# A change to a kernel

A Trainium2 kernel in Tile. Each change is traced through the code before it is run; then its result is given, and at the end why.

## The inputs

From the reference program:

~~~python
D_MODEL = 2048
BATCH = 1
SEQ = 512
DEPTH = 1
CHUNK = 64
GDN_HEAD_DIM = 128
GDN_WIDTH = D_MODEL // 2
GDN_HEADS = GDN_WIDTH // GDN_HEAD_DIM
SC_WIDTH = D_MODEL - GDN_WIDTH
GDN_CONV = 4
SC_CONV = 3
FFN_CONV = 3
N_MEM = 256
XATTN_HEADS = 4
XATTN_HEAD_DIM = D_MODEL // XATTN_HEADS
D_FF = ((8 * D_MODEL // 3 + 255) // 256) * 256
N_MIX_IN = 4 * GDN_WIDTH + 2 * GDN_HEADS + 3 * SC_WIDTH
EPS = 1e-6
kernel_name = 'hybrid_gdn_shortconv_memxattn_convffn'
_drawn_inputs = setup_inputs
def setup_inputs(seed: int = 0) -> dict:
    key = jax.random.key(seed)
    ks = jax.random.split(key, 24)
    L, D = DEPTH, D_MODEL
    out_scale = (3 * DEPTH) ** -0.5
    def normal(k, shape, std):
        return jax.random.normal(k, shape, jnp.float32) * std
    def gain(k, shape):
        return 1.0 + normal(k, shape, 0.02)
    dt = jnp.exp(jax.random.uniform(ks[6], (L, GDN_HEADS), jnp.float32,
                                    math.log(1e-3), math.log(1e-1)))
    return {
        'x': normal(ks[0], (BATCH, SEQ, D), 1.0),
        'mem': normal(ks[1], (BATCH, N_MEM, D), 1.0),
        'mix_norm': gain(ks[2], (L, D)),
        'w_mix_in': normal(ks[3], (L, D, N_MIX_IN), D ** -0.5),
        'gdn_conv': normal(ks[4], (L, GDN_CONV, 3 * GDN_WIDTH), GDN_CONV ** -0.5),
        'gdn_a_log': jnp.log(jax.random.uniform(ks[5], (L, GDN_HEADS), jnp.float32, 1.0, 16.0)),
        'gdn_dt_bias': dt + jnp.log(-jnp.expm1(-dt)),
        'gdn_out_norm': gain(ks[7], (L, GDN_HEAD_DIM)),
        'sc_conv': normal(ks[8], (L, SC_CONV, SC_WIDTH), SC_CONV ** -0.5),
        'w_mix_out': normal(ks[9], (L, D, D), D ** -0.5 * out_scale),
        'xattn_norm': gain(ks[10], (L, D)),
        'mem_norm': gain(ks[11], (L, D)),
        'w_xq': normal(ks[12], (L, D, D), D ** -0.5),
        'w_xk': normal(ks[13], (L, D, D), D ** -0.5),
        'w_xv': normal(ks[14], (L, D, D), D ** -0.5),
        'w_xo': normal(ks[15], (L, D, D), D ** -0.5 * out_scale),
        'ffn_norm': gain(ks[16], (L, D)),
        'w_ffn_up': normal(ks[17], (L, D, 2 * D_FF), D ** -0.5),
        'ffn_conv': normal(ks[18], (L, FFN_CONV, 2 * D_FF), FFN_CONV ** -0.5),
        'w_ffn_down': normal(ks[19], (L, D_FF, D), D_FF ** -0.5 * out_scale),
        'final_norm': gain(ks[20], (D,)),
    }
def setup_inputs(seed=0):
    import zlib
    import numpy as np
    out = dict(_drawn_inputs(seed))
    spreads = {}
    factors = {'mix_norm': 3.627,
     'gdn_out_norm': 24.706,
     'xattn_norm': 8.0,
     'mem_norm': 8.0,
     'ffn_norm': 21.286,
     'final_norm': 8.252}
    for name, (base, spread) in spreads.items():
        noise = np.random.default_rng([zlib.crc32(name.encode()), seed]).standard_normal(out[name].shape)
        drawn = base * np.exp(spread * noise) if base else spread * noise
        out[name] = __import__('jax').numpy.asarray(drawn.astype(out[name].dtype))
    for name, factor in factors.items():
        out[name] = (out[name] * factor).astype(out[name].dtype)
    return out
~~~

## The kernel

This version passes the check below. Parts that the changes do not touch are left out, as marked.

~~~python
from contextlib import ExitStack
import numpy as np
import concourse.bass as bass
import concourse.tile as tile
from concourse import mybir
from concourse._compat import with_exitstack
F32 = mybir.dt.float32
F32R = mybir.dt.float32r
AF = mybir.ActivationFunctionType
ALU = mybir.AluOpType
AX = mybir.AxisListType
P = 128
S = 512
D = 2048
KT = D // P
H = 8
NMEM = 256
XH = 4
XD = D // XH
DFF = 5632
NF = DFF // P
FC = 4
EPS = 1e-6
NEG = -1.0e30
WST = 5
WARM = 12
B = 32
NB = P // B
G = 8
CB = B // G
C_MIXN, C_XN, C_MEMN, C_FFNN, C_FINN = 0, 16, 32, 48, 64
C_GCONV = 80
C_SCONV = C_GCONV + 24 * 4
C_FCONV = C_SCONV + 8 * 3
C_GAIN = C_FCONV + 88 * 3
C_ALOG = C_GAIN + 1
C_DTB = C_ALOG + 8
NCOL = C_DTB + 8
M_ID, M_U, M_ADDU, M_STRU, M_BLK = range(5)
NMASK = 5
def masks():
    r = np.arange(P)
    row, col = r[:, None], r[None, :]
    out = np.zeros((P, NMASK, P), np.float32)
    out[:, M_ID] = row == col
    out[:, M_U] = row <= col
    out[:, M_ADDU] = np.where(row <= col, 0.0, NEG)
    out[:, M_STRU] = row < col
    out[:, M_BLK] = row // B == col // B
    return out
def identities():
    out = np.zeros((4 * NB, G, CB, B), np.float32)
    for c in range(B):
        out[:, c // CB, c % CB, c] = 1.0
    return out.reshape(P, CB, B)
@with_exitstack
def trunk(ctx: ExitStack, tc: tile.TileContext, g):
    nc = tc.nc
    cpool = ctx.enter_context(tc.tile_pool(name="cpool", bufs=1))
    tp = ctx.enter_context(tc.tile_pool(name="tp", bufs=64))
    wp = ctx.enter_context(tc.tile_pool(name="wp", bufs=3))
    sp = ctx.enter_context(tc.tile_pool(name="sp", bufs=2))
    psm = ctx.enter_context(tc.tile_pool(name="psm", bufs=3, space=bass.MemoryType.PSUM))
    psg = ctx.enter_context(tc.tile_pool(name="psg", bufs=5, space=bass.MemoryType.PSUM))
    dpool = ctx.enter_context(tc.tile_pool(name="dpool", bufs=1, space=bass.MemoryType.DRAM))
    wk_d = dpool.tile([KT, P, XH * NMEM], F32, tag="wk_d", name="wk_d")
    mo_d = dpool.tile([2 * XH, P, D], F32, tag="mo_d", name="mo_d")
    x1_d = dpool.tile([KT, P, S], F32, tag="x1_d", name="x1_d")
    nd_d = [dpool.tile([4, NB, B, B], F32, tag=f"nd_d{i}", name=f"nd_d{i}") for i in range(2)]
    xd_d = [dpool.tile([4, NB, B, B], F32, tag=f"xd_d{i}", name=f"xd_d{i}") for i in range(2)]
    y_d = dpool.tile([H, P, S], F32, tag="y_d", name="y_d")
    x2_d = dpool.tile([KT, P, S], F32, tag="x2_d", name="x2_d")
    hid_d = dpool.tile([NF, P, S], F32, tag="hid_d", name="hid_d")
    gc_d = dpool.tile([4, H, P], F32, tag="gc_d", name="gc_d")
    uid = [0]
    def nm(s):
        uid[0] += 1
        return f"{s}_{uid[0]}"
    def T(s, dt=F32):
        return tp.tile([P, S], dt, tag="t", name=nm(s))
    def PM(s="pm"):
        return psm.tile([P, S], F32, tag="pm", name=nm(s))
    def PG(s="pg"):
        return psg.tile([P, S], F32, tag="pg", name=nm(s))
    def v4(ap):
        return ap.rearrange("p (j c) -> p j c", j=4)
    def f(ap):
        return ap.bitcast(F32)
    def bc(ap, n):
        return ap.unsqueeze(2).broadcast_to([P, ap.shape[1], n])
    cols = cpool.tile([P, NCOL], F32, tag="cols", name="cols")
    nc.sync.dma_start(cols[:, :C_FFNN], g["cols"][:, :C_FFNN])
    mk = cpool.tile([P, NMASK, P], F32, tag="mk", name="mk")
    ones = cpool.tile([P, P], F32, tag="ones", name="ones")
    nc.vector.memset(ones, 1.0)
    onesr = cpool.tile([P, P], F32R, tag="onesr", name="onesr")
    nc.vector.tensor_copy(onesr, ones)
    def col(c, n=1):
        return cols[:, c : c + n]
    def mrep(i):
        return mk[:, i : i + 1, :].broadcast_to([P, 4, P])
    cst = cpool.tile([P, 4], F32, tag="cst", name="cst")
# ... lines 103 to 105 left out
    def wpiece(src):
        st = wp.tile([P, 1024], F32, tag="wst", name=nm("wst"), bufs=WST)
        shape = list(src.shape)
        stv = st
        if len(shape) == 3:
            stv = st.rearrange("p (a b) -> p a b", a=shape[1])
        nc.sync.dma_start(stv, src)
        hi = wp.tile([P, 1024], F32R, tag="whi", name=nm("whi"))
        lo = wp.tile([P, 1024], F32R, tag="wlo", name=nm("wlo"))
        nc.scalar.copy(hi, st)
        nc.vector.tensor_tensor(lo, st, f(hi), op=ALU.subtract)
        return hi, lo
    def split(t, s):
        th, tl = T(s + "h", F32R), T(s + "l", F32R)
        nc.scalar.copy(th, t)
        nc.vector.tensor_tensor(tl, t, f(th), op=ALU.subtract)
        return th, tl
    def mm3(ps, wh, wl, xh, xl, first, last):
        nc.tensor.matmul(ps, wh, xh, start=first, stop=False)
        nc.tensor.matmul(ps, wh, xl, start=False, stop=False)
        nc.tensor.matmul(ps, wl, xh, start=False, stop=last)
    def proj(src, xs, ps, kt=KT, per=8, ready=None):
        for i in range(kt // per):
            hi, lo = ready[i] if ready else wpiece(src(i))
            for k in range(per):
                kk = i * per + k
                xh, xl = xs[kk]
                mm3(ps, hi[:, k * P : (k + 1) * P], lo[:, k * P : (k + 1) * P], xh, xl, kk == 0, kk == kt - 1)
    clock = [0.0]
    chains = []
    def weave(chain, wait):
        chains.append([chain, clock[0] + wait])
    def tick(cost):
        clock[0] += cost
        for c in list(chains):
            if c[1] <= clock[0]:
                held = next(c[0], None)
                if held is None:
                    chains.remove(c)
                else:
                    clock[0] += held[0]
                    c[1] = clock[0] + held[1]
    tiles = []
# ... lines 149 to 154 left out
    def wproj(ps, xs):
        for i in range(2):
            while order and len(ahead) < 2:
                ahead.append(wpiece(g["w_mix"][order.pop(0)]))
            hi, lo = ahead.pop(0)
            for k in range(8):
                kk = i * 8 + k
                mm3(ps, hi[:, k * P : (k + 1) * P], lo[:, k * P : (k + 1) * P], *xs[kk], kk == 0, kk == KT - 1)
                tick(0.65)
    def rsqrt(ms, ps, scale, bias):
        n = ms.shape[1]
        def tmp(s2):
            if n >= 256:
                return T(s2)[:, :n]
            return sp.tile([P, n], F32, tag=f"rs{n}{s2}", name=nm(s2))
# ... lines 170 to 177 left out
    def rstd(ps, ms):
        nc.vector.tensor_scalar(ms, ps, 1.0 / D, EPS, op0=ALU.mult, op1=ALU.add)
        return rsqrt(ms, ps, 1.0 / D, cst[:, 0:1])
    def rstd_rows(accs):
        n = accs[0].shape[1]
        ps = PM("psn")[:, :n]
        for i, acc in enumerate(accs):
            nc.tensor.matmul(ps, ones, acc, start=i == 0, stop=i == len(accs) - 1)
        return rstd(ps, T("ms")[:, :n])
    def add_squares(acc, x, first):
        if first:
            nc.scalar.activation(acc, x, AF.Square)
        else:
            sq = T("sq")[:, : x.shape[1]]
            nc.scalar.activation(sq, x, AF.Square)
            nc.gpsimd.tensor_tensor(acc, acc, sq, op=ALU.add)
    macc = cpool.tile([P, S], F32, tag="macc", name="macc")
    mws = []
    m2s = [T("mem") for _ in range(KT // 2)]
    def load_mem(i):
        nc.sync.dma_start(m2s[i].rearrange("p (k m) -> p k m", k=2), g["mem"][2 * i : 2 * i + 2].rearrange("k p m -> p k m"))
    def mem_parts(i):
        mh, ml = T("mwh", F32R), T("mwl", F32R)
        for k in range(2):
            sl = slice(k * NMEM, (k + 1) * NMEM)
            c = col(C_MEMN + 2 * i + k)
            nc.scalar.activation(mh[:, sl], m2s[i][:, sl], AF.Identity, scale=c)
            nc.vector.scalar_tensor_tensor(ml[:, sl], m2s[i][:, sl], c, f(mh)[:, sl], op0=ALU.mult, op1=ALU.subtract)
            mws.append((mh[:, sl], ml[:, sl]))
    early, eraw = {}, {}
    def early_load(m):
        for q in range(2):
            eraw[q, m] = T("ew")
            nc.sync.dma_start(eraw[q, m], g["w_xk"][q, m // 2][:, m % 2 * S : (m % 2 + 1) * S])
    def early_parts(m):
        for q in range(2):
            early[q, m] = split(eraw[q, m], "ew")
    warm = PM("warm")
    for _ in range(WARM):
        nc.tensor.matmul(v4(warm), onesr, onesr.unsqueeze(1).broadcast_to([P, 4, P]), start=True, stop=True)
    with tc.manual_schedule(engines={mybir.EngineType.Activation, mybir.EngineType.DVE, mybir.EngineType.SP}):
        for m in range(4):
            load_mem(2 * m)
            early_load(m)
            load_mem(2 * m + 1)
        nc.sync.dma_start(cols[:, C_FFNN:], g["cols"][:, C_FFNN:])
        for m in range(4):
            mem_parts(2 * m)
            early_parts(m)
            mem_parts(2 * m + 1)
        add_squares(macc, m2s[0], True)
        na = cpool.tile([P, H], F32, tag="na", name="na")
        nc.scalar.activation(na, col(C_ALOG, 8), AF.Exp)
        hgain = cpool.tile([P, 1], F32, tag="hgain", name="hgain")
        nc.vector.tensor_scalar(hgain, col(C_GAIN), 0.5, None, op0=ALU.mult)
    rmem = cpool.tile([P, 2, NMEM], F32, tag="rmem", name="rmem")
    def mem_norm():
        rmem_t = rstd_rows([macc[:, :NMEM], macc[:, NMEM:]])
        for k in range(2):
            nc.vector.tensor_copy(rmem[:, k, :], rmem_t)
    def mem_proj(w, begin=False):
        out, held = [], []
        for n2 in range(KT // 2):
            if begin and n2 == 0:
                ps = [PG("psk")[:, :NMEM] for _ in range(2)]
                for i in range(2):
                    for k in range(8):
                        for q in range(2):
                            hi, lo = early[q, 2 * i + k // 4]
                            c = slice(k % 4 * P, (k % 4 + 1) * P)
                            mm3(ps[q], hi[:, c], lo[:, c], *mws[8 * i + k], i == 0 and k == 0, i == 1 and k == 7)
                for i in range(1, KT // 2):
                    add_squares(macc, m2s[i], False)
            else:
                bank = (PG if begin else PM)("psk")
                ps = [bank[:, q * NMEM : (q + 1) * NMEM] for q in range(2)]
                for q in range(2):
                    proj(lambda i: w[2 * n2 + q, i], mws, ps[q])
            held.append(ps)
            if begin and n2 < 2:
                continue
            if begin and n2 == 2:
                mem_norm()
            for ps in held:
                t = T("kt")
                for q in range(2):
                    nc.vector.tensor_tensor(t[:, q * NMEM : (q + 1) * NMEM], ps[q], rmem[:, q], op=ALU.mult)
                th, tl = T("kth", F32R), T("ktl", F32R)
                nc.scalar.copy(th, t)
                nc.vector.tensor_tensor(tl, t, f(th), op=ALU.subtract)
                for q in range(2):
                    out.append((th[:, q * NMEM : (q + 1) * NMEM], tl[:, q * NMEM : (q + 1) * NMEM]))
            held = []
        return out
    with tc.manual_schedule(engines={mybir.EngineType.PE}):
        kts = mem_proj(g["w_xk"], True)
    nc.vector.tensor_copy(mk[:, 0, 0:1], f(kts[0][0])[:, 0:1])
    nc.sync.dma_start(mk, g["masks"])
    ident = mk[:, M_ID, :]
    idb = cpool.tile([P, CB, B], F32, tag="idb", name="idb")
    nc.vector.tensor_copy(idb[:, 0, 0:1], f(kts[0][0])[:, 0:1])
    nc.sync.dma_start(idb, g["idb"])
    xacc = cpool.tile([P, S], F32, tag="xacc", name="xacc")
    xts = []
    def load_x():
        if len(xts) < KT:
            xts.append(T("x0"))
            nc.gpsimd.dma_start(xts[-1], g["x"][len(xts) - 1])
    for i in range(3):
        load_x()
    for i in range(KT):
        load_x()
        add_squares(xacc, xts[i], i == 0)
        wkt = [T("wka"), T("wkb")]
        for q in range(2):
            hi, lo = wpiece(g["w_xq"][i, q])
            ps = PG("pswk")
            for hh in range(2):
                for k in range(4):
                    kk = (2 * q + hh) * 4 + k
                    kl = hh * 4 + k
                    mm3(ps[:, hh * NMEM : (hh + 1) * NMEM], hi[:, kl * P : (kl + 1) * P], lo[:, kl * P : (kl + 1) * P], kts[kk][0], kts[kk][1], k == 0, k == 3)
            nc.scalar.activation(wkt[q], ps, AF.Identity, scale=col(C_XN + i))
            nc.scalar.dma_start(wk_d[i][:, q * S : (q + 1) * S], wkt[q])
    vts = mem_proj(g["w_xv"])
    NG = 2 * H
    wba = T("wba")[:, : KT * NG].rearrange("p (k n) -> p k n", k=KT)
    nc.sync.dma_start(wba, g["w_ba"])
    wb = T("wbs", F32R).rearrange("p (k n) -> p k n", k=KT)
    nc.scalar.copy(wb[:, :, 0:NG], wba)
    nc.vector.tensor_tensor(wb[:, :, NG:], wba, f(wb[:, :, 0:NG]), op=ALU.subtract)
    r0 = rstd_rows([xacc])
    hs = []
    with tc.manual_schedule(engines={mybir.EngineType.PE}):
        for hd in range(XH):
            for ng in range(4):
                while len(hs) < min(KT, (hd * 4 + ng + 1) * KT // 13 + 1):
                    i = len(hs)
                    nc.vector.scalar_tensor_tensor(xts[i], xts[i], col(C_MIXN + i), r0, op0=ALU.mult, op1=ALU.mult)
                    hs.append(split(xts[i], "h"))
                pss = [PG("psmo") for _ in range(2)]
                for q in range(2):
                    hi, lo = wpiece(g["w_xo"][hd, ng, q])
                    for mt in range(2):
                        for k in range(2):
                            kk = q * 2 + k
                            vh, vl = vts[hd * 4 + kk]
                            msl = slice(mt * P, (mt + 1) * P)
                            wsl = slice(k * S, (k + 1) * S)
                            nc.tensor.matmul(pss[mt], vh[:, msl], hi[:, wsl], start=kk == 0, stop=False)
                            nc.tensor.matmul(pss[mt], vh[:, msl], lo[:, wsl], start=False, stop=False)
                            nc.tensor.matmul(pss[mt], vl[:, msl], hi[:, wsl], start=False, stop=kk == 3)
                for mt in range(2):
                    mt_t = T("mo")
                    nc.scalar.copy(mt_t, pss[mt])
                    nc.scalar.dma_start(mo_d[2 * hd + mt][:, ng * S : (ng + 1) * S], mt_t)
        psba = PM("psba")
        for k in range(KT):
            nc.tensor.matmul(psba[: 2 * NG], wb[:, k], hs[k][0], start=k == 0, stop=False)
            nc.tensor.matmul(psba[:NG], wb[:, k, 0:NG], hs[k][1], start=False, stop=k == KT - 1)
    def C32(s):
        return cpool.tile([P, 4, H], F32, tag=s, name=s)
    def rep4(ap):
        return ap.unsqueeze(1).broadcast_to([P, 4, H])
    beta, gr, tmp1 = C32("beta"), C32("gr"), C32("tmp1")
    gc, gl, kd, egl = C32("gc"), C32("gl"), C32("kd"), C32("egl")
    def gates(ps):
        rows = T("rows")[: 4 * H]
        nc.scalar.copy(rows, ps[: 4 * H])
        yield 0, 1.5
        pst = PG("psbt")
        for j in range(4):
            nc.tensor.transpose(pst[:, j * 4 * H : (j + 1) * 4 * H], rows[:, j * P : (j + 1) * P], ident[: 4 * H, : 4 * H])
        bat2 = cpool.tile([P, 4, 4 * H], F32, tag="bat2", name="bat2")
        nc.vector.tensor_copy(bat2, pst[:, : 16 * H].rearrange("p (j n) -> p j n", j=4))
        bat = cpool.tile([P, 4, 2 * H], F32, tag="bat", name="bat")
        nc.vector.tensor_tensor(bat, bat2[:, :, : 2 * H], bat2[:, :, 2 * H :], op=ALU.add)
        nc.scalar.activation(beta, bat[:, :, 0:8], AF.Exp, scale=-1.0)
        nc.vector.tensor_scalar(beta, beta, 1.0, None, op0=ALU.add)
        nc.vector.reciprocal(beta, beta)
        nc.vector.tensor_tensor(gr, bat[:, :, 8:16], rep4(col(C_DTB, 8)), op=ALU.add)
        nc.vector.scalar_tensor_tensor(tmp1, gr, -1.0, gr, op0=ALU.mult, op1=ALU.max)
        nc.scalar.activation(tmp1, tmp1, AF.Exp, scale=-1.0)
        nc.scalar.activation(tmp1, tmp1, AF.Ln, bias=1.0)
        nc.vector.scalar_tensor_tensor(gr, gr, 0.0, tmp1, op0=ALU.max, op1=ALU.add)
        nc.vector.scalar_tensor_tensor(gr, gr, -1.0, rep4(na), op0=ALU.mult, op1=ALU.mult)
        yield 0.9, 8.0
        psc = PG("psgc")
        gr2 = gr.rearrange("p j h -> p (j h)")
        nc.tensor.matmul(psc[:, 0:32], mk[:, M_U, :], gr2, start=True, stop=True)
        nc.tensor.matmul(psc[:, 32:64], ones, gr2, start=True, stop=True)
        nc.vector.tensor_copy(gc.rearrange("p j h -> p (j h)"), psc[:, 0:32])
        nc.vector.tensor_copy(gl.rearrange("p j h -> p (j h)"), psc[:, 32:64])
        nc.vector.tensor_tensor(kd, gl, gc, op=ALU.subtract)
        nc.scalar.activation(kd, kd, AF.Exp)
        nc.scalar.activation(egl, gl, AF.Exp)
        yield 0.9, 1.5
        psg_t = PG("psgt")
        nc.tensor.transpose(psg_t[0:32, 0:P], gc.rearrange("p j h -> p (j h)"), ident)
        gct = cpool.tile([32, P], F32, tag="gct", name="gct")
        nc.scalar.copy(gct, psg_t[0:32, 0:P])
        nc.gpsimd.dma_start(gc_d.rearrange("j h c -> (j h) c"), gct)
        yield 0.2, 0
    weave(gates(psba), 0)
    def conv(ps, acc, c, taps):
        nc.scalar.activation(acc, ps, AF.Identity, scale=col(c + taps - 1))
        for i in range(1, taps):
            nc.vector.scalar_tensor_tensor(acc[:, i:], ps[:, : S - i], col(c + taps - 1 - i), acc[:, i:], op0=ALU.mult, op1=ALU.add)
    ys = [None] * KT
    def qkvz(h):
        out = []
        for t in range(3):
            ps = PM("psq")
            wproj(ps, hs)
            acc = T("cv")
            conv(ps, acc, C_GCONV + (t * 8 + h) * 4, 4)
            th = T("th")
            nc.scalar.activation(th, acc, AF.Tanh, scale=0.5)
            nc.vector.scalar_tensor_tensor(acc, th, 1.0, acc, op0=ALU.add, op1=ALU.mult)
            out.append(acc)
            if t == (0 if h else 2):
                gb = T("gb")
                nc.gpsimd.dma_start(v4(gb), gc_d[:, h, :].unsqueeze(0).broadcast_to([P, 4, P]))
        z = T("z")
        weave(delta(h, *out, z, gb), 6.0)
        ps = PM("psz")
        wproj(ps, hs)
        nc.scalar.activation(z, ps, AF.Tanh, scale=0.5)
        nc.vector.scalar_tensor_tensor(z, z, 1.0, ps, op0=ALU.add, op1=ALU.mult)
    def four(ps, lhs, rhs):
        for j in range(4):
            nc.tensor.matmul(v4(ps)[:, j], lhs(j), rhs(j), start=True, stop=True)
    def delta(h, q, k, v, z, gb):
        q4, k4, v4_ = v4(q), v4(k), v4(v)
        dt = T("dt")
        for j in range(4):
            nc.vector.scalar_tensor_tensor(v4(dt)[:, j], v4(gb)[:, j], gc[:, j, h : h + 1], mk[:, M_ADDU, :], op0=ALU.subtract, op1=ALU.add)
        nc.scalar.activation(dt, dt, AF.Exp)
        qd, ke = T("qd"), gb
        nc.scalar.activation(ke, gb, AF.Exp)
        nc.gpsimd.tensor_tensor(qd, ke, q, op=ALU.mult)
        nc.gpsimd.tensor_tensor(ke, ke, k, op=ALU.mult)
        dts = T("dts")
        nc.gpsimd.tensor_tensor(v4(dts), v4(dt), mrep(M_STRU), op=ALU.mult)
        pst = PG("pskt")
        for j in range(4):
            nc.tensor.transpose(v4(pst)[:, j], k4[:, j], ident)
        psk = PG("pskk")
        four(psk, lambda j: k4[:, j], lambda j: k4[:, j])
        yield 1.4, 2.5
        ss = sp.tile([P, 4], F32, tag="ss", name=nm("ss"))
        junk = T("junk")
        for j in range(4):
            nc.scalar.activation(v4(junk)[:, j], v4(pst)[:, j], AF.Square, accum_out=ss[:, j : j + 1])
        nc.vector.tensor_scalar(ss, ss, 4.0 * EPS, None, op0=ALU.add)
        bk = sp.tile([P, 4], F32, tag="bk", name=nm("bk"))
        nc.vector.reciprocal(bk, ss)
        nc.vector.tensor_tensor(bk, bk, beta[:, :, h], op=ALU.mult)
        nk = sp.tile([P, 4], F32, tag="nk", name=nm("nk"))
        nc.scalar.activation(nk, ss, AF.Ln, scale=0.25)
        nc.scalar.activation(nk, nk, AF.Exp, scale=0.5)
        kx = T("kx")
        nc.vector.tensor_tensor(v4(kx), v4(pst), bc(kd[:, :, h], P), op=ALU.mult)
        nt = T("nt")
        for j in range(4):
            nc.vector.scalar_tensor_tensor(v4(nt)[:, j], v4(psk)[:, j], bk[:, j : j + 1], v4(dts)[:, j], op0=ALU.mult, op1=ALU.mult)
        psq = PG("pskq")
        four(psq, lambda j: k4[:, j], lambda j: q4[:, j])
        psv = PG("psvt")
        for j in range(4):
            nc.tensor.transpose(v4(psv)[:, j], v4_[:, j], ident)
        nc.vector.tensor_tensor(dt, psq, dt, op=ALU.mult)
        at = dt
        nc.vector.tensor_tensor(v4(v), v4(psv), bc(nk, P), op=ALU.mult)
        yield 1.4, 2.5
        nd = T("nd")
        nc.vector.tensor_tensor(v4(nd), v4(nt), mrep(M_BLK), op=ALU.mult)
        ndc = T("ndc")[:, : 4 * B].rearrange("p (j c) -> p j c", j=4)
        nc.vector.tensor_reduce(ndc, v4(nd).rearrange("p j (b c) -> p j c b", c=B), axis=AX.X, op=ALU.add)
        nc.sync.dma_start(nd_d[h % 2].rearrange("j b r c -> (b r) j c"), ndc)
        ab = []
        for i in range(2):
            t = T("ab")
            src = nd_d[h % 2][:, :, i * B // 2 : (i + 1) * B // 2, :].rearrange("j b r c -> (j b) (r c)")
            nc.sync.dma_start(t, src.unsqueeze(1).broadcast_to([4 * NB, G, B * B // 2]))
            ab.append(t.rearrange("p (r c) -> p r c", c=B))
        x = T("xb")[:, : CB * B].rearrange("p (c r) -> p c r", c=CB)
        nc.gpsimd.tensor_copy(x, idb)
        tm = T("tm")
        yield 0, 12.0
        for m in range(B - 1):
            r = B - 1 - m
            t = tm[:, : r * CB].rearrange("p (c i) -> p c i", c=CB)
            am = ab[m // (B // 2)][:, m % (B // 2), m + 1 :].unsqueeze(1).broadcast_to([P, CB, r])
            nc.vector.tensor_tensor(t, am, x[:, :, m : m + 1].broadcast_to([P, CB, r]), op=ALU.mult)
            nc.vector.tensor_tensor(x[:, :, m + 1 :], x[:, :, m + 1 :], t, op=ALU.subtract)
            if m % 3 == 2:
                yield 0, 2.5
        nc.sync.dma_start(xd_d[h % 2].rearrange("j b (g c) r -> (j b g) c r", g=G), x)
        xd = T("xd")[:, : 4 * B].rearrange("p (j r) -> p j r", j=4)
        nc.sync.dma_start(xd, xd_d[h % 2].rearrange("j b c r -> (b c) j r"))
        pt = T("pt")
        blk = mk[:, M_BLK, :].rearrange("p (b c) -> p b c", c=B).unsqueeze(1).broadcast_to([P, 4, NB, B])
        nc.vector.tensor_tensor(v4(pt).rearrange("p j (b c) -> p j b c", c=B), xd.unsqueeze(2).broadcast_to([P, 4, NB, B]), blk, op=ALU.mult)
        yield 0, 17.5
        psa = PG("psa")
        for j in range(4):
            nc.tensor.transpose(v4(psa)[:, j], v4(pt)[:, j], ident)
        bt = T("bt")
        nc.scalar.copy(bt, psa)
        yield 0.5, 8.0
        for s in (32, 64):
            pairs = [(slice(2 * i * s, (2 * i + 1) * s), slice((2 * i + 1) * s, (2 * i + 2) * s)) for i in range(P // (2 * s))]
            ps1 = PG("ps1")
            ww = T("ww")
            for ev, od in pairs:
                for j in range(4):
                    nc.tensor.matmul(v4(ps1)[od, j, ev], v4(nt)[ev, j, od], v4(bt)[ev, j, ev], start=True, stop=True)
                nc.scalar.copy(v4(ww)[od, :, ev], v4(ps1)[od, :, ev])
            yield 0.5, 4.0
            ps2 = PG("ps2")
            for ev, od in pairs:
                for j in range(4):
                    nc.tensor.matmul(v4(ps2)[ev, j, od], v4(ww)[od, j, ev], v4(pt)[od, j, od], start=True, stop=True)
            if s == 32:
                ev, od = pairs[0]
                for j in range(4):
                    nc.tensor.matmul(v4(ps2)[od, j, ev], v4(pt)[od, j, od], v4(ww)[od, j, ev], start=True, stop=True)
                nc.vector.tensor_tensor(v4(bt)[od, :, ev], v4(bt)[od, :, ev], v4(ps2)[od, :, ev], op=ALU.subtract)
            for ev, od in pairs:
                nc.vector.tensor_tensor(v4(pt)[ev, :, od], v4(pt)[ev, :, od], v4(ps2)[ev, :, od], op=ALU.subtract)
            yield 0.7, 4.0
        pso = PG("pso")
        st = None
        for j in range(4):
            r = v4(v)[:, j]
            if j:
                pr = PG("pr")
                nc.tensor.matmul(pr[:, :P], v4(ke)[:, j], st, start=True, stop=True)
                nc.vector.tensor_tensor(r, r, pr[:, :P], op=ALU.subtract)
                yield 0.3, 2.0
            pv = PG("pv")
            nc.tensor.matmul(pv[:, :P], v4(pt)[:, j], r, start=True, stop=True)
            vn = sp.tile([P, P], F32, tag="vn", name=nm("vn"))
            nc.scalar.activation(vn, pv[:, :P], AF.Identity, scale=bk[:, j : j + 1])
            yield 0.3, 1.8
            if j:
                nc.tensor.matmul(v4(pso)[:, j], st, v4(qd)[:, j], start=True, stop=False)
            nc.tensor.matmul(v4(pso)[:, j], vn, v4(at)[:, j], start=j == 0, stop=True)
            if j < 3:
                pss = PG("pss")
                nc.tensor.matmul(pss[:, :P], v4(kx)[:, j], vn, start=True, stop=True)
                sn = sp.tile([P, P], F32, tag="st", name=nm("st"))
                if j:
                    nc.vector.scalar_tensor_tensor(sn, st, egl[:, j, h : h + 1], pss[:, :P], op0=ALU.mult, op1=ALU.add)
                else:
                    nc.vector.tensor_copy(sn, pss[:, :P])
                st = sn
            yield 0.6, 2.5
        s1 = T("s1")
        nc.scalar.activation(q, q, AF.Square, scale=0.128)
        nc.scalar.activation(s1, pso, AF.Square)
        nc.gpsimd.tensor_tensor(s1, s1, q, op=ALU.add)
        sh, sl = split(s1, "sn")
        yield 0, 9.0
        psn = PG("psn")
        nc.tensor.matmul(psn, onesr, sh, start=True, stop=False)
        nc.tensor.matmul(psn, onesr, sl, start=False, stop=True)
        nc.scalar.activation(s1, psn, AF.Ln, bias=cst[:, 1:2], scale=1.0 / P)
        nc.scalar.activation(s1, s1, AF.Exp, scale=-0.5)
        y = T("y")
        nc.vector.scalar_tensor_tensor(y, pso, hgain, s1, op0=ALU.mult, op1=ALU.mult)
        nc.gpsimd.tensor_tensor(y, y, z, op=ALU.mult)
        nc.sync.dma_start(y_d[h], y)
        yield 0.5, 0
    for h in range(H):
        qkvz(h)
    for i in range(8):
        for t in (1, 2, 0):
            ps = PM("pssc")
            wproj(ps, hs)
            if t == 1:
                cg = T("cg")
                nc.scalar.copy(cg, ps)
            elif t == 2:
                nc.vector.tensor_tensor(cg, ps, cg, op=ALU.mult)
                y = T("ysc")
                c = C_SCONV + 3 * i
                nc.scalar.activation(y, cg, AF.Identity, scale=col(c + 2))
                for a in (1, 2):
                    nc.vector.scalar_tensor_tensor(y[:, a:], cg[:, : S - a], col(c + 2 - a), y[:, a:], op0=ALU.mult, op1=ALU.add)
            else:
                nc.vector.tensor_tensor(y, ps, y, op=ALU.mult)
        ys[8 + i] = y
    while chains:
        tick(1.0)
    for h in range(H):
        ys[h] = T("yg")
        nc.sync.dma_start(ys[h], y_d[h])
    yp = [split(y, "yp") for y in ys]
    acc1 = cpool.tile([P, S], F32, tag="macc", name="acc1")
    x1p = []
    for n in range(KT):
        ps = PM("psx1")
        proj(lambda i: g["w_mo"][n, i], yp, ps)
        x0 = T("x0r")
        nc.sync.dma_start(x0, g["x"][n])
        nc.vector.tensor_tensor(x0, ps, x0, op=ALU.add)
        nc.sync.dma_start(x1_d[n], x0)
        add_squares(acc1, x0, n == 0)
        x1p.append(split(x0, "x1"))
    rs1 = cpool.tile([P, 4], F32, tag="rs1", name="rs1")
    nrs = cpool.tile([P, 4], F32, tag="nrs", name="nrs")
    def att_norm():
        psr = PG("psr")
        for j in range(4):
            nc.tensor.matmul(psr[:, j : j + 1], acc1[:, j * P : (j + 1) * P], ones[:, 0:1], start=True, stop=True)
        ms4 = cpool.tile([P, 4], F32, tag="ms4", name="ms4")
        nc.vector.tensor_scalar(rs1, rstd(psr[:, 0:4], ms4), XD**-0.5, None, op0=ALU.mult)
        nc.vector.tensor_scalar(nrs, rs1, -1.0, None, op0=ALU.mult)
    pth = [T("pth", F32R) for _ in range(8)]
    ptl = [T("ptl", F32R) for _ in range(8)]
    probs = []
    def turn():
        while probs:
            j, gq, pr = probs.pop(0)
            pt4 = PG("ppt")
            for a in range(4):
                nc.tensor.transpose(v4(pt4)[:, a], v4(pr)[:, a], ident)
            for a in range(4):
                dst = slice(j * P, (j + 1) * P)
                nc.scalar.copy(pth[4 * gq + a][:, dst], v4(pt4)[:, a])
                nc.vector.tensor_tensor(ptl[4 * gq + a][:, dst], v4(pt4)[:, a], f(pth[4 * gq + a])[:, dst], op=ALU.subtract)
    for half in range(2):
        for gq in range(2):
            pss = [(PG if gq else PM)("pss") for _ in range(2)]
            for kp in range(KT // 2):
                hi, lo = wpiece(wk_d[2 * kp : 2 * kp + 2, :, gq * S : (gq + 1) * S].rearrange("k p m -> p k m"))
                for tq in range(2):
                    tsl = slice((2 * half + tq) * P, (2 * half + tq + 1) * P)
                    for k in range(2):
                        kk = 2 * kp + k
                        xh, xl = x1p[kk]
                        wsl = slice(k * S, (k + 1) * S)
                        nc.tensor.matmul(pss[tq], xh[:, tsl], hi[:, wsl], start=kk == 0, stop=False)
                        nc.tensor.matmul(pss[tq], xh[:, tsl], lo[:, wsl], start=False, stop=False)
                        nc.tensor.matmul(pss[tq], xl[:, tsl], hi[:, wsl], start=False, stop=kk == KT - 1)
            turn()
            if half == 0 and gq == 0:
                att_norm()
            for tq in range(2):
                j = 2 * half + tq
                s3 = pss[tq].rearrange("p (h m) -> p h m", h=2)
                mx = sp.tile([P, 2], F32, tag="mx", name=nm("mx"))
                nc.vector.tensor_reduce(mx, s3, axis=AX.X, op=ALU.max)
                nc.vector.tensor_scalar(mx, mx, nrs[:, j : j + 1], None, op0=ALU.mult)
                pr = T("pr")
                p3 = pr.rearrange("p (h m) -> p h m", h=2)
                sm = sp.tile([P, 2], F32, tag="sm", name=nm("sm"))
                for hh in range(2):
                    nc.scalar.activation(p3[:, hh], s3[:, hh], AF.Exp, bias=mx[:, hh : hh + 1], scale=rs1[:, j : j + 1], accum_out=sm[:, hh : hh + 1])
                nc.vector.reciprocal(sm, sm)
                nc.vector.tensor_tensor(p3, p3, bc(sm, NMEM), op=ALU.mult)
                probs.append((j, gq, pr))
    pp = list(zip(pth, ptl))
    acc2 = cpool.tile([P, S], F32, tag="xacc", name="acc2")
    S2 = S // 2
    LO, HI = slice(0, S2), slice(S2, S)
    HK = KT // 2
    x2s, x2w = [], []
    order2 = [(i % 2) * HK + i // 2 for i in range(KT)]
    def out_piece():
        n = order2[len(x2w)]
        x2w.append(wpiece(mo_d[:, :, n * P : (n + 1) * P].rearrange("k p n -> p k n")))
    def out_proj(part):
        if part == 0:
            x2s.append(PM("psx2"))
        ps, (hi, lo) = x2s[-1], x2w[len(x2s) - 1]
        for k in range(4 * part, 4 * part + 4):
            mm3(ps, hi[:, k * P : (k + 1) * P], lo[:, k * P : (k + 1) * P], *pp[k], k == 0, k == 7)
    xop = {r: [] for r in (1, 2, 3, 4, 5, 6, 7)}
    spool = ctx.enter_context(ExitStack())
    tb = spool.enter_context(tc.tile_pool(name="tb", bufs=7))
    def TB(s, dt=F32):
        return tb.tile([P, S], dt, tag="tb", name=nm(s))
    b11 = []
    def up_prepare(k, xa, xb):
        tt = nc.vector.tensor_tensor
        tc_, td = TB("tc"), TB("td")
        tt(tc_[:, LO], xa[:, HI], xa[:, LO], op=ALU.subtract)
        tt(tc_[:, HI], xb[:, HI], tc_[:, LO], op=ALU.subtract)
        tt(td[:, LO], xa[:, HI], xb[:, HI], op=ALU.subtract)
        tt(td[:, HI], xb[:, LO], tc_[:, HI], op=ALU.subtract)
        if k % 2 == 0:
            b11[:] = [T("b11h", F32R), T("b11l", F32R)]
        sl = HI if k % 2 else LO
        bh, bl = b11
        nc.scalar.copy(bh[:, sl], xa[:, LO])
        tt(bl[:, sl], xa[:, LO], f(bh)[:, sl], op=ALU.subtract)
        xop[1].append((bh[:, sl], bl[:, sl]))
        for t, left, right in ((xb, 2, 3), (tc_, 5, 6), (td, 7, 4)):
            th, tl = split(t, "xo")
            xop[left].append((th[:, LO], tl[:, LO]))
            xop[right].append((th[:, HI], tl[:, HI]))
    tt = nc.vector.tensor_tensor
    def raw(src):
        t = wp.tile([P, 1024], F32, tag="wst", name=nm("wst"), bufs=WST)
        nc.sync.dma_start(t, src)
        return t
    def wsplit(t):
        hi = wp.tile([P, 1024], F32R, tag="whi", name=nm("whi"))
        lo = wp.tile([P, 1024], F32R, tag="wlo", name=nm("wlo"))
        nc.scalar.copy(hi, t)
        nc.vector.tensor_tensor(lo, t, f(hi), op=ALU.subtract)
        return hi, lo
    def pair_loads(i, buf):
        w11, w12, w21, w22 = (g["w_up"][q] for q in ((i, 0), (i, 1), (NF + i, 0), (NF + i, 1)))
        s1 = buf("s1")
        if i == 1:
            nc.gpsimd.dma_start(s1, w21)
        else:
            nc.sync.dma_start(s1, w21)
            nc.gpsimd.dma_start(s1, w22, accum_op=ALU.add)
        a11, a22, a12 = raw(w11), raw(w22), raw(w12)
        if i == 1:
            return a11, a12, a22, s1, s1
        s3 = buf("s3")
        nc.scalar.activation(s3, a11, AF.Identity, scale=-1.0)
        nc.gpsimd.dma_start(s3, w21, accum_op=ALU.add)
        return a11, a12, a22, s1, s3
    turn()
    out_piece()
    xs1 = None
    for idx in range(KT):
        n = order2[idx]
        if idx + 1 < KT:
            out_piece()
        if idx == KT - 2:
            a11, a12, a22, s1, s3 = pair_loads(0, lambda t: wp.tile([P, 1024], F32, tag="wst", name=nm(t), bufs=WST))
            first = [a11, a12, a22, s1, s3]
        out_proj(0)
        out_proj(1)
        if idx == KT - 1:
            first += [wsplit(a11), wsplit(a12)]
            tt(a11, s1, a11, op=ALU.subtract)
            tt(a12, a12, a11, op=ALU.subtract)
        ps = x2s[-1]
        x1 = TB("x2")
        nc.sync.dma_start(x1, x1_d[n])
        nc.vector.tensor_tensor(x1, ps, x1, op=ALU.add)
        nc.scalar.dma_start(x2_d[n], x1)
        add_squares(acc2, x1, idx == 0)
        xs = TB("xs")
        nc.scalar.activation(xs, x1, AF.Identity, scale=col(C_FFNN + n))
        if idx % 2:
            up_prepare(idx // 2, xs1, xs)
        xs1 = xs
    spool.close()
    us = ctx.enter_context(tc.tile_pool(name="us", bufs=4, reuse_waits="tile"))
    def US(t):
        return us.tile([P, 1024], F32, tag="us", name=nm(t))
    def product(ps, w, r, first):
        hi, lo = w
        for k in range(HK):
            c = slice(k * P, (k + 1) * P)
            xh, xl = xop[r][k]
            nc.tensor.matmul(ps, hi[:, c], xh, start=first and k == 0, stop=False, skip_group_check=True)
            nc.tensor.matmul(ps, hi[:, c], xl, start=False, stop=False, skip_group_check=True)
            nc.tensor.matmul(ps, lo[:, c], xh, start=False, stop=k == HK - 1, skip_group_check=True)
    NC_ = NF // FC
    GN = 4
    acc3 = cpool.tile([P, S], F32, tag="macc", name="acc3")
    x3 = []
    def bank(gq, q):
        return (PG if q < 2 or (q == 3 and gq % 2 == 0) else PM)("psd")
    steps = [(gq, c) for gq in range(KT // GN) for c in range(NC_)]
    raws, parts_, ws = {}, {}, {}
    def hid_load(i):
        if i < len(steps):
            raws[i] = [T("hid") for _ in range(FC)]
            for k in range(FC):
                nc.gpsimd.dma_start(raws[i][k], hid_d[steps[i][1] * FC + k])
    def hid_split(i, k):
        if i < len(steps):
            parts_.setdefault(i, []).append(split(raws[i][k], "hd"))
    def w_split(p):
        if p < 2 * len(steps):
            gq, c = steps[p // 2]
            ws[p] = wpiece(g["w_dn"][c, gq * GN // 2 + p % 2])
    r2 = []
    def unit_conv(u, t):
        cv = T("ucv")
        cc = C_FCONV + 3 * t
        nc.scalar.activation(cv, u, AF.Identity, scale=col(cc + 2))
        for a in (1, 2):
            nc.vector.scalar_tensor_tensor(cv[:, a:], u[:, : S - a], col(cc + 2 - a), cv[:, a:], op0=ALU.mult, op1=ALU.add)
        return cv
    def gate_half(i, ug):
        tt(ug, ug, r2[0], op=ALU.mult)
        cv = unit_conv(ug, i)
        nc.scalar.activation(cv, cv, AF.Silu)
        return cv
    def up_half(i, px, uu, gate):
        tt(uu[:, LO], px, r2[0][:, LO], op=ALU.mult)
        tt(uu[:, HI], uu[:, HI], r2[0][:, HI], op=ALU.mult)
        cv = unit_conv(uu, NF + i)
        tt(gate, gate, cv, op=ALU.mult)
        nc.scalar.dma_start(hid_d[i], gate)
# ... lines 786 to 800 left out
        py = PM("py")[:, :S2]
# ... lines 802 to 846 left out
    TAIL = 2
    L = len(steps)
    o2, wt = {}, {}
    def gain(n, half):
        if (n // 2, half) not in o2:
            o2[n // 2, half] = T("o2")
        dst = o2[n // 2, half][:, n % 2 * S2 : (n % 2 + 1) * S2]
        nc.scalar.activation(dst, x3[n][:, (LO, HI)[half]], AF.Identity, scale=col(C_FINN + n))
    gains = [(n, half) for n in range(KT - GN) for half in range(2)]
    def w_split_tail(i, n2):
        gq, c = steps[i]
        t = raw(g["w_dn"][c, gq * GN // 2 + n2])
        wt[i, n2] = []
        for k2 in range(2):
            sl = slice(k2 * S, (k2 + 1) * S)
            wh, wl = T("wth", F32R), T("wtl", F32R)
            nc.scalar.copy(wh, t[:, sl])
            tt(wl, t[:, sl], f(wh), op=ALU.subtract)
            wt[i, n2].append((wh, wl))
    with tc.manual_schedule(engines={mybir.EngineType.Activation, mybir.EngineType.DVE, mybir.EngineType.Pool}):
        for i, (gq, c) in enumerate(steps[: L - TAIL]):
# ... lines 868 to 872 left out
            if c == nc_ - 4:
                for q in range(GN):
                    x3.append(T("x3"))
                    nc.gpsimd.dma_start(x3[-1], x2_d[gq * GN + q])
            for n2 in range(GN // 2):
                p = 2 * i + n2
# ... lines 879 to 919 left out
    def out_pair(j, half, r3):
        ts = (LO, HI)[half]
        if (j, half) in o2:
            o = o2[j, half]
            ov = o.rearrange("p (k s) -> p k s", k=2)
            tt(ov, ov, r3.unsqueeze(1).broadcast_to([P, 2, S2]), op=ALU.mult)
        else:
            o = T("o")
            for k in range(2):
                n = 2 * j + k
                nc.vector.scalar_tensor_tensor(o[:, k * S2 : (k + 1) * S2], x3[n][:, ts], col(C_FINN + n), r3, op0=ALU.mult, op1=ALU.mult)
        nc.sync.dma_start(g["out"][2 * j : 2 * j + 2, :, ts].rearrange("k p s -> p k s"), o.rearrange("p (k s) -> p k s", k=2))
# ... lines 932 to 950 left out
def kernel(**inputs):
# ... lines 952 to 954 left out
    W = 1024
    def tiles(w):
        n = w.shape[1] // P
        return np.ascontiguousarray(w.reshape(2, 8, P, n, P).transpose(3, 0, 2, 1, 4)).reshape(n, 2, P, 1024)
# ... lines 959 to 965 left out
    def vec(v):
        return v.reshape(-1, P).T
    def taps(w):
        return w.reshape(w.shape[0], -1, P).transpose(2, 1, 0).reshape(P, -1)
# ... lines 970 to 990 left out
    g = {n: nc.dram_tensor(f"in_{n}", v.shape, F32, kind="ExternalInput").ap() for n, v in arrays.items()}
    g["out"] = nc.dram_tensor("out_x", (KT, P, S), F32, kind="ExternalOutput").ap()
# ... lines 993 to 998 left out
~~~

## The check

Each version is built for the chip and then run in the instruction-level simulator with its race detector on. The run must end, and the outputs must be finite and agree with the reference within bounds. A version can fail by a data race, a semaphore race, a deadlock, NaN or inf, wrong values, a read of memory that it has not written, or a refusal by the build. The simulator fills memory that was never written with NaN and refuses most reads of bytes that still belong to an earlier tile. Tile gives a tile its slot at its first write; tiles of one tag take their slots in the order in which the code first writes them, while other ready work may be reordered; a deadlock over slots is found when the kernel is built.

## Change 1, to the kernel above

~~~diff
--- before.py
+++ after.py
@@ -384,6 +384,10 @@
         for i in range(1, taps):
             nc.vector.scalar_tensor_tensor(acc[:, i:], ps[:, : S - i], col(c + taps - 1 - i), acc[:, i:], op0=ALU.mult, op1=ALU.add)
     ys = [None] * KT
+    dstack = ctx.enter_context(ExitStack())
+    dq = dstack.enter_context(tc.tile_pool(name="dq", bufs=8))
+    def DQ(s):
+        return dq.tile([P, S], F32, tag="dq", name=nm(s))
     def qkvz(h):
         out = []
         for t in range(3):
@@ -398,7 +402,7 @@
             if t == (0 if h else 2):
                 gb = T("gb")
                 nc.gpsimd.dma_start(v4(gb), gc_d[:, h, :].unsqueeze(0).broadcast_to([P, 4, P]))
-        z = T("z")
+        z = DQ("z")
         weave(delta(h, *out, z, gb), 6.0)
         ps = PM("psz")
         wproj(ps, hs)
@@ -413,12 +417,12 @@
         for j in range(4):
             nc.vector.scalar_tensor_tensor(v4(dt)[:, j], v4(gb)[:, j], gc[:, j, h : h + 1], mk[:, M_ADDU, :], op0=ALU.subtract, op1=ALU.add)
         nc.scalar.activation(dt, dt, AF.Exp)
-        qd, ke = T("qd"), gb
+        dts = T("dts")
+        nc.gpsimd.tensor_tensor(v4(dts), v4(dt), mrep(M_STRU), op=ALU.mult)
+        qd, ke = DQ("qd"), gb
         nc.scalar.activation(ke, gb, AF.Exp)
         nc.gpsimd.tensor_tensor(qd, ke, q, op=ALU.mult)
         nc.gpsimd.tensor_tensor(ke, ke, k, op=ALU.mult)
-        dts = T("dts")
-        nc.gpsimd.tensor_tensor(v4(dts), v4(dt), mrep(M_STRU), op=ALU.mult)
         pst = PG("pskt")
         for j in range(4):
             nc.tensor.transpose(v4(pst)[:, j], k4[:, j], ident)
@@ -433,23 +437,26 @@
         bk = sp.tile([P, 4], F32, tag="bk", name=nm("bk"))
         nc.vector.reciprocal(bk, ss)
         nc.vector.tensor_tensor(bk, bk, beta[:, :, h], op=ALU.mult)
+        kx = T("kx")
+        nc.vector.tensor_tensor(v4(kx), v4(pst), bc(kd[:, :, h], P), op=ALU.mult)
+        yield 0, 1.5
         nk = sp.tile([P, 4], F32, tag="nk", name=nm("nk"))
         nc.scalar.activation(nk, ss, AF.Ln, scale=0.25)
         nc.scalar.activation(nk, nk, AF.Exp, scale=0.5)
-        kx = T("kx")
-        nc.vector.tensor_tensor(v4(kx), v4(pst), bc(kd[:, :, h], P), op=ALU.mult)
         nt = T("nt")
         for j in range(4):
             nc.vector.scalar_tensor_tensor(v4(nt)[:, j], v4(psk)[:, j], bk[:, j : j + 1], v4(dts)[:, j], op0=ALU.mult, op1=ALU.mult)
+        yield 0, 1.5
         psq = PG("pskq")
         four(psq, lambda j: k4[:, j], lambda j: q4[:, j])
         psv = PG("psvt")
         for j in range(4):
             nc.tensor.transpose(v4(psv)[:, j], v4_[:, j], ident)
+        yield 1.4, 1.0
         nc.vector.tensor_tensor(dt, psq, dt, op=ALU.mult)
         at = dt
         nc.vector.tensor_tensor(v4(v), v4(psv), bc(nk, P), op=ALU.mult)
-        yield 1.4, 2.5
+        yield 0, 1.5
         nd = T("nd")
         nc.vector.tensor_tensor(v4(nd), v4(nt), mrep(M_BLK), op=ALU.mult)
         ndc = T("ndc")[:, : 4 * B].rearrange("p (j c) -> p j c", j=4)
@@ -493,6 +500,7 @@
             for ev, od in pairs:
                 for j in range(4):
                     nc.tensor.matmul(v4(ps1)[od, j, ev], v4(nt)[ev, j, od], v4(bt)[ev, j, ev], start=True, stop=True)
+            for ev, od in pairs:
                 nc.scalar.copy(v4(ww)[od, :, ev], v4(ps1)[od, :, ev])
             yield 0.5, 4.0
             ps2 = PG("ps2")
@@ -538,18 +546,20 @@
         nc.scalar.activation(q, q, AF.Square, scale=0.128)
         nc.scalar.activation(s1, pso, AF.Square)
         nc.gpsimd.tensor_tensor(s1, s1, q, op=ALU.add)
+        yield 0, 3.0
         sh, sl = split(s1, "sn")
-        yield 0, 9.0
+        yield 0, 6.0
         psn = PG("psn")
         nc.tensor.matmul(psn, onesr, sh, start=True, stop=False)
         nc.tensor.matmul(psn, onesr, sl, start=False, stop=True)
         nc.scalar.activation(s1, psn, AF.Ln, bias=cst[:, 1:2], scale=1.0 / P)
         nc.scalar.activation(s1, s1, AF.Exp, scale=-0.5)
+        yield 0.5, 2.5
         y = T("y")
         nc.vector.scalar_tensor_tensor(y, pso, hgain, s1, op0=ALU.mult, op1=ALU.mult)
         nc.gpsimd.tensor_tensor(y, y, z, op=ALU.mult)
         nc.sync.dma_start(y_d[h], y)
-        yield 0.5, 0
+        yield 0, 0
     for h in range(H):
         qkvz(h)
     for i in range(8):
@@ -571,6 +581,7 @@
         ys[8 + i] = y
     while chains:
         tick(1.0)
+    dstack.close()
     for h in range(H):
         ys[h] = T("yg")
         nc.sync.dma_start(ys[h], y_d[h])
~~~

### Trace

1. Hunks in order.
 - H1: new pool `dq` (8 slots of 2048 B, tag "dq") on its own stack, with `DQ`.
 - H2: `z` moves from tag "t" to "dq".
 - H3: `dts` is written before `qd`/`ke`; `qd` moves to "dq".
 - H4: `kx` moves before `nk`. Yields are added after `kx`, after `nt`, and between the psq/psv matmuls and their reads; the last yield there is shortened.
 - H5: the copies of `ps1` move after all its matmuls.
 - H6: yields around `split(s1)` and before `y`.
 - H7: `dstack.close()` after the chains drain.

2. Space. `dq` needs 8 × 2048 = 16384 B per partition, alongside cpool, tp, wp and sp. The passing code later opens `us`, 4 slots of 1024 × 4 B = 16384 B, beside the same four pools. `tb` (14336 B) opens after `dstack.close()` and is closed before `us`. The peak with `dq` therefore equals the peak with `us`, which fits. `dq` is the newest pool when it closes, so stack order holds.

3. Is every new-pool tile written before it is read? `z` is written by `nc.scalar.activation(z, ps, AF.Tanh, scale=0.5)` and updated on VectorE. It is read by `nc.gpsimd.tensor_tensor(y, y, z, ...)` at the end of the chain, about 140 clock units later. `qd` is written whole from `ke` and `q`, and read by the `pso` matmuls. Both are SBUF fp32 tiles, legal for GpSimd and TensorE. `q` is overwritten by `Square` only after `qd` and `psq` have been emitted, so the tracked order is kept.

4. Does moving `dts` alter data? It reads `dt` after its `Exp` and before `tensor_tensor(dt, psq, dt)`, as before. `ke` is `gb` in place: the four `dt` instructions read `gb` first, then `Exp` overwrites it. The order is intact.

5. Can eight "dq" slots stall? First writes run qd0, z0, qd1, z1, and so on: a chain starts 6 units after `weave`, inside the z projection of 16 × 0.65 = 10.4. A head takes 64 ticks = 41.6 units plus segment costs. qd4 needs a slot from head 0. Four heads later is at least 166 units, while chain 0 lasts about 145, so all readers of qd0 and z0 have been emitted by then. No cycle arises.

6. The slower chains raise a sharper question. `bk` has 2 slots (pool `sp`) and lives from segment 2 to the last `vn`. bk of chain 2 waits for chain 0's last `vn`. `nt` of chain 2 needs that bk, and `nt` is in tag "t", whose first writes keep code order. If chain 0's second `ww` were emitted after chain 2's `nt`, `ww` would wait for `nt`, and `nt` for chain 0: a deadlock. The change adds 3 units of wait before `ww`, so the clock is run by hand from `weave(delta(0))` = 0.

7. Chain 0:
 - seg1 at 6.5 (cost 1.4, due 10.4); bk/kx at 10.5; nt at 12.45; psq/psv at 14.4; their reads at 17.1; nd at 19.05 (due 31.05).
 - Loop parts at 31.4, 34.0, 36.6, 39.2, 41.8, 44.4, 47.0, 49.6, 52.95, 55.55. `weave` of chain 1 falls at 44.4, after 64 ticks.
 - Loop end and DMAs at 58.15 (due 75.65); psa at 75.8; ps1/ww for s=32 at 84.75; ps2 at 89.8, cost 0.7, clock 90.5, due 94.5.
 - Tick 128 ends here, so `weave` of chain 2 is at 90.5, due 96.5.
 - ww for s=64 at 95.05.
 
 Chain 2's seg1 is at 96.85 and its `nt` is about 6 units after that. The last `ww` of chain 0 comes roughly 8 units ahead of chain 2's `nt`. From there to chain 0's last `vn` only `sp` and PSUM tiles are taken. Later pairs are spaced wider, because more chain costs fall between them. The tag-"t" cycle does not close.

8. PSUM slots: `psg` has 5. Does holding banks over more yields exhaust them? With chain 2 in its early segments, chain 0 holds `pso` and chain 1 (in its loop) holds none. Chain 2 holds pskt and pskk, then pskk alone while `nt` waits on bk, then psq and psv. psq is freed by `tensor_tensor(dt, psq, dt)` and psv by the product with `nk`; neither needs bk. pskt is freed by the `Square`s and `kx`, which do not need bk either. The worst standing set is pso, psk, psq, psv = 4, leaving one for chain 0's pr/pv/pss. psq and psv also drain independently, so chain 0 can go on and free bk.

9. H5: at s=32 pair 0 takes rows 0–31 and writes partitions 32–63; pair 1 takes rows 64–95 and writes 96–127, all in one bank. The ScalarE copy of pair 0 used to sit between them; now they are adjacent on TensorE. Can the two row tiles collide? The Trainium skill's PSUM page gives AWS's warning about different row tiles in one bank, and measures the error for the same bank × quadrant. These outputs lie in quadrants 1 and 3. The unchanged `ps2` loop already issues rows 32–63 → quadrant 0 and rows 96–127 → quadrant 2 back to back in one bank, in a version that passes this same simulator. Each matmul is a single start/stop, so a cleared `has_written` bit loses no partial sum. The copies read only what their own pairs wrote, and Tile orders TensorE against ScalarE in a bank.

10. H6: `s1` is split after a yield; it stays live and nobody else writes it. psn is read by `Ln` before the new yield. `pso` stays live about 3 units longer, until `y`. When chain 0 is at this tail, chain 2 is past its early segments or holds at most two banks, and chain 1 may start its own `pso`: 2 + 2 leaves a slot. Tag "t" is relieved by two tiles a head, so it gains room.

11. H7: by then `while chains` has emitted every reader of "dq". `tb` reuses the bytes under Tile's release tracking. `us` is 2 KiB larger than `tb`, so its last part may cover old "dq" bytes. `us` is opened with `reuse_waits="tile"`. Those readers lie ahead of the `y_d` stores, the reloads on the sync queue and the whole output projection, so the first `us` writes come long after them. What the option does exactly is not shown, so a small doubt stays.

12. Values: all arithmetic is the same, only regrouped in time. Lines of `rsqrt` and `kernel` that are left out are not touched by the change.

13. Weighing. The riskiest new access is the adjacent `ps1` matmuls from two row tiles into one bank; distinct quadrants and the identical shape of `ps2` close it. The near slot cycle through bk is closed by `ww` at 95.05 against chain 2's start at 96.85. The forecast is a pass, with residual risk in slot scheduling and byte reuse.

Verdict before the run: it passes the check (chance of passing: 82 in 100).

### Result

The version deadlocked.

~~~text
DeadlockException: Deadlock detected!
Tile bk_866_5488 (needed by I-5489, InstReciprocal from kernel.py::438) is waiting for a slot of tag 'bk' of pool 'sp' (bufs=2); all of that tag's slots are held by bk_746_4647, bk_801_5040.
Tile psz_937_5905 (needed by I-5912, InstMatmult from kernel.py::124) is waiting for a slot of tag 'pm' of pool 'psm' (bufs=3); all of that tag's slots are held by psq_870_5521, psq_900_5646, psq_919_5760.
Tile whi_968_6060 (needed by I-6062, InstTensorCopy from kernel.py::115) is waiting for a slot of tag 'whi' of pool 'wp' (bufs=3); all of that tag's slots are held by whi_928_5845, whi_939_5908, whi_950_5987.
Tile wst_1019_6370 (needed by I-6371, InstDMACopy from kernel.py::112) is waiting for a slot of tag 'wst' of pool 'wp' (bufs=5); all of that tag's slots are held by wst_1002_6226, wst_1012_6317, wst_967_6058, wst_982_6122, wst_996_6183.
If the tiles on a line above must be live at the same time, raise bufs= for their tag or give some of them another tag.
  line 1004, in kernel: with tile.TileContext(nc) as tc:
~~~

## Trying a fix

The bk line is the root: head 2's bk_866 needs the slot of bk_746 (head 0), freed by its last vn. Head 2's nt reads bk. Continuing step 7's clock, that nt is emitted at 102.85 and head 1's xd and pt at 104.15, so tag "t" order puts pt behind nt. Head 1's psa, near 122, reads pt and precedes head 0's last pv, near 130, in tag "pg". So last vn waits for psa, pt, nt, bk_866 and last vn again. The longer waits of H4 put pt behind nt. The psz, whi and wst lines are head 3's projections, backed up behind nt by their cv tiles. Three heads hold bk at once, so bk needs three slots; shortening waits would leave a fragile order. Tags ss and nk are released early and need no more.

~~~diff
--- before.py
+++ after.py
@@ -435,5 +435,5 @@
             nc.scalar.activation(v4(junk)[:, j], v4(pst)[:, j], AF.Square, accum_out=ss[:, j : j + 1])
         nc.vector.tensor_scalar(ss, ss, 4.0 * EPS, None, op0=ALU.add)
-        bk = sp.tile([P, 4], F32, tag="bk", name=nm("bk"))
+        bk = sp.tile([P, 4], F32, tag="bk", name=nm("bk"), bufs=3)
         nc.vector.reciprocal(bk, ss)
         nc.vector.tensor_tensor(bk, bk, beta[:, :, h], op=ALU.mult)
~~~

Head 2's bk takes the third slot, so nt and the tiles behind it proceed. Head 3's bk, near 147, comes after head 0's last vn, near 130, so three slots suffice. The cost is one small padded slot in sp; the printed pools leave likely a few KiB. PSUM peaks at four held banks plus one, and vn and st of two heads do not overlap. A hidden slot shortage or byte reuse remains the residual risk. Chance of passing: 85 in 100.

The patched version passed the check.

The pass confirms that a third `bk` slot opens the cycle, so the patch cures the fault; the patched version was not run on a chip. It keeps the whole change, for one more small slot. Shortening the waits of H4 is another place. The run measures none of the clock values. One of them was counted wrongly before the run: with the costs of all three chains, head 3's `weave` falls at 142.8, so its `bk` comes near 153 or 154, not near 147. That is still after head 0's last `vn` near 130, so the argument for three slots stands. In the cause, "head 3's projections" holds for `psz_937`; `whi_968` and `wst_1019` are loaded in head 4's.

## Why change 1 failed

By the check's text, tiles of one tag are first written in code order, so a tile that waits for a slot holds back later tiles of every tag in which its readers first write a tile. The passing kernel also had two `bk` slots. The new yields delay `xd` by 3.0 units of wait but `nt` by one wait of 1.5, so likely the middle head's `xd` and `pt` came before that `nt` there.

On a chip. The build stops while the instructions are being ordered, so no program exists and nothing reaches a chip.

The trace in hindsight. Step 6 asked the right question, but step 7 followed only the oldest head's own "t" tiles: "The tag-"t" cycle does not close". It left out the middle head, whose loop end falls between chain 2's `nt` and chain 0's last `pv` when step 7's clock is run on with the costs of all three chains.

Step 8 counted PSUM banks ("leaving one for chain 0's pr/pv/pss") and assumed that a free bank lets chain 0 go on. It ignored that tag "pg" is first written in code order too. Its claim that chain 0 "can go on and free bk" was false. Step 7's "Later pairs are spaced wider" was asserted without a count for later heads. Step 13 repeats step 7's error: `ww` at 95.05 against 96.85 closes only the oldest head's part of the cycle through `bk`.

To carry over. When yields are added to interleaved chains whose small tiles have fewer slots than there are chains in flight, follow the first-write order of every shared tag through all the live chains, the middle one included. Counting free slots is not enough. Where the order of two first writes hangs on the clock, run it with the costs of every live chain.
